# A change to a kernel

A Trainium2 kernel in Tile. Each change is traced through the code before it is run; then its result is given, and at the end why.

## The inputs

From the reference program:

~~~python
D_MODEL = 1024
BATCH = 1
SEQ = 256
DEPTH = 2
HEAD_DIM = 64
N_HEADS = D_MODEL // HEAD_DIM
MOBA_HEADS = N_HEADS // 2
DIL_HEADS = N_HEADS - MOBA_HEADS
MOBA_BLOCK = 256
MOBA_TOPK = 3
MOBA_QCHUNK = 16
DIL_PAIRS = ((128, 1), (512, 4), (2048, 16))
DIL_BLOCK = 128
NSA_HEADS = N_HEADS
NSA_GROUPS = 4
NSA_HPG = NSA_HEADS // NSA_GROUPS
NSA_CMP_LEN = 32
NSA_CMP_STRIDE = 16
NSA_CMP_HIDDEN = 2 * HEAD_DIM
NSA_SEL_BLOCK = 64
NSA_SEL_TOPN = 16
NSA_WINDOW = 512
NSA_WIN_BLOCK = 128
NSA_QCHUNK = 32
NSA_FORCE = 1.0e6
REL_BUCKETS = 32
REL_MAX_DIST = 2048
FFN_HIDDEN = -((-8 * D_MODEL) // (3 * 256)) * 256
PLE_DIM = 256
N_EVEN = (DEPTH + 1) // 2
N_ODD = DEPTH // 2
RMS_EPS = 1e-6
ATTN_SCALE = HEAD_DIM ** -0.5
F32 = jnp.float32
N_HEADS_2 = 8
N_KV_HEADS = 2
ATTN_WIDTH = N_HEADS_2 * HEAD_DIM
KV_WIDTH = N_KV_HEADS * HEAD_DIM
WINDOW = 128
BLOCK = 128
ROPE_DIM = HEAD_DIM // 4
ROPE_THETA = 500000.0
CONV_WIDTH = D_MODEL - ATTN_WIDTH
CONV_K = 3
N_EXPERT_GROUPS = 4
def setup_inputs(seed=0):
    out = dict(first_inputs(seed))
    for name, value in second_inputs(seed + 1).items():
        if name != "x":
            out[name + "_2"] = value
    return out
def setup_inputs(seed=0):
    import zlib
    import numpy as np
    out = dict(_drawn_inputs(seed))
    spreads = {}
    factors = {'norm_mix': 5.418,
     'norm_ffn': 2.821,
     'norm_ple': 8.0,
     'qn_moba': 8.0,
     'kn_moba': 8.0,
     'qn_dil': 8.0,
     'kn_dil': 8.0,
     'qn_nsa': 8.0,
     'kn_cmp': 8.0,
     'kn_slc': 8.0,
     'kn_win': 8.0,
     'cmp_k_pos': 7.999,
     'cmp_k_b1': 8.0,
     'cmp_k_b2': 8.0,
     'cmp_v_b1': 8.0,
     'cmp_v_b2': 5.48,
     'attn_sink_2': 8.0,
     'norm_attn_out_2': 4.325,
     'norm_conv_out_2': 4.967,
     'norm_ffn_2': 3.546,
     'b_router_group_2': 5.258,
     'b_router_expert_2': 4.737,
     'norm_final_2': 2.731}
    for name, (base, spread) in spreads.items():
        noise = np.random.default_rng([zlib.crc32(name.encode()), seed]).standard_normal(out[name].shape)
        drawn = base * np.exp(spread * noise) if base else spread * noise
        out[name] = jnp.asarray(drawn.astype(out[name].dtype))
    for name, factor in factors.items():
        out[name] = (out[name] * factor).astype(out[name].dtype)
    return out
~~~

## The kernel

This version passes the check below. Parts that the changes do not touch are left out, as marked.

~~~python
import math
from contextlib import ExitStack
import numpy as np
import concourse.bass as bass
import concourse.tile as tile
from concourse import mybir
from concourse._compat import with_exitstack
F32 = mybir.dt.float32
F32R = mybir.dt.float32r
BF16 = mybir.dt.bfloat16
I32 = mybir.dt.int32
AF = mybir.ActivationFunctionType
ALU = mybir.AluOpType
AX = mybir.AxisListType
S = 256
# ... lines 16 to 26 left out
def _constants():
    p = np.arange(128)
    t = np.arange(S).reshape(2, 128).T
# ... lines 30 to 60 left out
def _cols(a):
    return a.reshape(-1, 128).T
# ... lines 63 to 94 left out
class Ring:
# ... lines 96 to 121 left out
    def get(self, key):
        self.pump()
        return self.tiles[key]
    def done(self, key):
        del self.tiles[key]
        self.live.pop(key).remove(key)
        self.pump()
class Split:
    def __init__(self, nc, ring, size):
        self.nc, self.ring, self.size = nc, ring, size
        self.jobs, self.at, self.made, self.free, self.low, self.pools = [], {}, {}, [], [], []
        self.second = nc.vector
# ... lines 134 to 140 left out
    def make(self, spare=0):
# ... lines 142 to 151 left out
        src = view(self.ring.get(key))
# ... lines 153 to 155 left out
        vh, vl = hi[:, :int(np.prod(shape))], lo[:, :int(np.prod(shape))]
        if len(shape) == 2:
            vh = vh.rearrange("p (a b) -> p a b", a=shape[0])
            vl = vl.rearrange("p (a b) -> p a b", a=shape[0])
        self.nc.scalar.copy(vh, src)
        self.made[name] = (vh, vl)
        self.low.append((self.second, vl, src, vh, key if last else None))
        return True
    def lows(self):
        for eng, vl, src, vh, key in self.low:
            eng.tensor_sub(vl, src, vh)
            if key:
                self.ring.done(key)
# ... lines 169 to 172 left out
    def get(self, job, ahead=True):
        while job not in self.made:
            assert self.make(), job
        if ahead:
            self.pump()
        self.lows()
        return self.made[job]
    def done(self, job):
        self.free[self.at[job]] = True
class Side:
    def __init__(self):
        self.jobs = []
    def later(self, n, fn):
        self.jobs.append([n, None, fn])
    def spawn(self, gen):
        self.step([0, gen, None])
    def step(self, job):
# ... lines 190 to 193 left out
        try:
            job[0] = next(gen)
# ... lines 196 to 206 left out
    def drain(self):
        while self.jobs:
            self.tick()
@with_exitstack
def tile_kernel(ctx: ExitStack, tc: tile.TileContext, x, out, cat, sat, stop=None):
    nc = tc.nc
    ctx.enter_context(tc.manual_schedule())
    const = ctx.enter_context(tc.tile_pool(name="const", bufs=1))
# ... lines 215 to 229 left out
    side = Side()
    XH, XL = (const.tile([128, 2, 8, 128], F32R, name="x" + n) for n in "hl")
    RB = 5
    ring = Ring(nc)
    ring.room(ctx.enter_context(tc.tile_pool(name="ring", bufs=RB, reuse_waits="tile")), RB)
    EXP, SILU = "natural_log_exp_and_others", "silu_and_others"
    nc.scalar.preload_act_table_set(EXP)
    def acc():
        return ps_a.tile([128, 512], F32, name="acc", tag="acc")
# ... lines 239 to 244 left out
    def rs(ss, scale, n, rows=128, bias=None, parts=False):
# ... lines 246 to 248 left out
        nc.scalar.activation(r, ss, AF.Ln, scale=scale, bias=bias)
        nc.vector.tensor_scalar(v, ss, scale, bias, ALU.mult, ALU.add)
        nc.scalar.activation(r, r, AF.Exp, scale=-0.5)
# ... lines 252 to 261 left out
    def mm3(o, lh, ll, rh, rl, start, stop):
        nc.tensor.matmul(o, lh, rh, start=start, stop=False)
        nc.tensor.matmul(o, lh, rl, start=False, stop=False)
        nc.tensor.matmul(o, ll, rh, start=False, stop=stop)
    class Norm:
        def __init__(self, gain, to=None, low=None):
# ... lines 268 to 282 left out
        def turn(self, t, raw=False):
# ... lines 284 to 294 left out
            for c in range(4):
                nc.scalar.activation(to[c], pts[0][:, f_[c]], AF.Copy, scale=self.gain[:, c:c + 1])
# ... lines 297 to 328 left out
    def in_hybrid(l, nm, skew):
        sp = split2 if l else split
        o = [[acc(), acc()] for _ in range(2)]
        seq = [("q", l, i) for i in range(4096 // sp.size)] + [("kv", l, i) for i in range(2048 // sp.size)]
        def piece(t, i):
            vh, vl = sp.get(seq[i])
            n = int(vh.shape[1])
            for c in range(n):
                k = n * seq[i][2] + c
                mm3(o[t][i >= 4096 // sp.size][:, :int(vh.shape[2])], XH[:, t, k], XL[:, t, k], vh[:, c, :], vl[:, c, :], k == 0, k == 7)
            if t:
                sp.done(seq[i])
# ... lines 341 to 349 left out
    def plan_hybrid(l):
        w, wo = x["w_in_2"][l], x["w_out_2"][l]
        sp = split2 if l else split
# ... lines 353 to 381 left out
    with ExitStack() as c1:
# ... lines 383 to 391 left out
        split = Split(nc, ring, 1024)
        split.room(pool("split", SB), SB)
        def plan_rows(name, w, nk, blocks=None):
            n1 = int(w.shape[1])
            for b in blocks or range((n1 + 511) // 512):
                lo = 512 * b
                wd = min(512, n1 - lo)
                for half in range((nk + 3) // 4):
                    kk = min(4, nk - 4 * half)
                    src = w[512 * half:512 * half + 128 * kk, lo:lo + wd].rearrange("(k p) n -> p k n", p=128)
                    if name == "ab" and b == 0:
                        ring.add((name, b, half), [(1024 * i, (2, wd), src[:, 2 * i:2 * i + 2, :]) for i in range(2)])
                    else:
                        ring.add((name, b, half), [(0, (kk, wd), src)])
                    for q in range(kk // 2):
                        split.add((name, b, 2 * half + q), (name, b, half),
                                  lambda t, q=q, kk=kk, wd=wd: t[:, :kk * wd].rearrange("p (k n) -> p k n", k=kk)[:, 2 * q:2 * q + 2, :],
                                  2 * q + 2 == kk)
        def plan_chunks(name, w, c2):
            ring.add((name, "t", c2), [(0, (2, 1024), w[256 * c2:256 * c2 + 256, :].rearrange("(k p) n -> p k n", p=128))])
            for s2 in range(2):
                split.add((name, 2 * c2 + s2), (name, "t", c2), lambda t, s2=s2: t[:, 1024 * s2:1024 * s2 + 1024], s2 == 1)
        def plan_rest(i):
            plan_rows(f"pp{i}", x["w_ple_proj"][i], 2)
            n = F // 128
            for j2 in range(n // 2):
                for nm in ("gate", "up"):
                    w = x["w_ffn_" + nm][i]
                    ring.add((nm, i, j2), [(0, (8, 256), w[:, 256 * j2:256 * j2 + 256].rearrange("(k p) n -> p k n", p=128))])
                ring.add(("d", i, j2), [(0, (2, 1024), x["w_ffn_down"][i][256 * j2:256 * j2 + 256, :].rearrange("(k p) n -> p k n", p=128))])
            def down(j):
                split.add(("d", i, j), ("d", i, j // 2), lambda t, s2=j % 2: t[:, 1024 * s2:1024 * s2 + 1024], j % 2 == 1)
            for j in range(n):
                for nm in ("gate", "up"):
                    split.add((nm, i, j), (nm, i, j // 2),
                              lambda t, s2=j % 2: t.rearrange("p (k n) -> p k n", k=8)[:, :, 128 * s2:128 * s2 + 128], j % 2 == 1)
                if 0 < j <= n - LATE:
                    down(j - 1)
            for j in range(n - LATE, n):
                down(j)
            plan_rows(f"pg{i}", x["w_ple_gate"][i], 8)
        plan_rows("ab", x["w_in_ab"][0], 8, [0, 1, 3, 4, 2, 5])
        for c2 in range(4):
            plan_chunks("oab", x["w_out_ab"][0], c2)
        plan_rest(0)
        plan_rows("nsa", x["w_in_nsa"][0], 8, [2])
        plan_rows("nsa", x["w_in_nsa"][0], 8, [3])
        for n in "kv":
            ring.add("w1" + n, [(0, (16, 128), x[f"cmp_{n}_w1"][0].rearrange("(j p) n -> p j n", p=128))])
        plan_rows("nsa", x["w_in_nsa"][0], 8, [0, 4])
        ring.add("gates", [(0, (8, 48), x["w_in_nsa"][0][:, 2560:2608].rearrange("(k p) n -> p k n", p=128))])
        split.add("gates", "gates", lambda t: t[:, :384].rearrange("p (k n) -> p k n", k=8), True)
        plan_rows("nsa", x["w_in_nsa"][0], 8, [1])
        for c2 in range(4):
            plan_chunks("onsa", x["w_out_nsa"][0], c2)
        plan_rest(1)
        for l in range(2):
            plan_hybrid(l)
            plan_moe(l)
        def proj(name, b, nq, pair=None, skew=None, mid=None, bank=acc, ahead=True):
            o = [bank(), bank()]
            xh, xl = pair or (XH, XL)
            def piece(q, t):
                vh, vl = split.get((name, b, q), ahead)
                for c in range(2):
                    k = 2 * q + c
                    mm3(o[t], xh[:, t, k], xl[:, t, k], vh[:, c, :], vl[:, c, :], k == 0, k == 2 * nq - 1)
            if skew:
                for t in range(2):
                    for q in range(nq):
                        if q == nq - 1 and t == 0:
                            skew()
                        if q == nq - 1 and t and mid:
                            mid()
                        piece(q, t)
                        if t:
                            split.done((name, b, q))
                        if q % 2:
                            side.tick()
                    yield t, o[t]
                return
            for q in range(nq):
                for t in range(2):
                    piece(q, t)
                split.done((name, b, q))
                side.tick()
            yield 0, o[0]
# ... lines 479 to 492 stand in the diff
                w = r[:, t * nh:t * nh + nh].unsqueeze(2).to_broadcast([128, nh, 64])
                if double:
                    for j in range(2):
                        nc.vector.tensor_mul(qn.rearrange("p (h j d) -> p h j d", h=nh, j=2)[:, :, j], v, w)
                else:
# ... lines 498 to 506 stand in the diff
                for c in range(n):
                    nc.tensor.transpose(pt[:, 128 * c:128 * c + 128], qn[t][:, 128 * c:128 * c + 128], ident)
                nc.scalar.activation(dst[:, :, 128 * t:128 * t + 128], pt[:, :128 * n].rearrange("p (c n) -> p c n", c=n), AF.Copy, scale=scale)
                yield 0
        def att_scores(sc, qT, kT, hp, kp):
            for lo, qs, n in ((0, slice(128, 256), 256), (256, slice(0, 128), 128)):
                for j in range(2):
                    r = slice(64 * j, 64 * j + 64)
                    nc.tensor.matmul(sc[j][:, lo:lo + n], qT[r, hp, qs], kT[r, kp, 0:n], start=True, stop=True)
        def att_bias(sc, T, hp):
            p = ptile([128, 2, 384], F32, "p", bufs=3)
            m = small.tile([128, 4], F32, name="m", tag="m")
            for j in range(2):
                nc.vector.tensor_tensor_reduce(out=p[:, j, 0:256], in0=sc[j][:, 0:256], in1=T[:, 2 * hp + j, :], scale=1.0,
                                               scalar=-3.0e38, op0=ALU.add, op1=ALU.max, accum_out=m[:, j:j + 1])
                nc.vector.tensor_tensor_reduce(out=p[:, j, 256:384], in0=sc[j][:, 256:384], in1=T[:, 2 * hp + j, 128:256], scale=1.0,
                                               scalar=-3.0e38, op0=ALU.add, op1=ALU.max, accum_out=m[:, 2 + j:3 + j])
            nm = small.tile([128, 4], F32, name="nm", tag="nm")
            nc.vector.tensor_scalar(nm, m, -1.0, None, ALU.mult)
            return p, nm
        def att_exp(p, nm):
            l = small.tile([128, 4], F32, name="l", tag="l")
            for j in range(2):
                nc.scalar.activation(p[:, j, 0:256], p[:, j, 0:256], AF.Exp, bias=nm[:, j:j + 1], accum_out=l[:, j:j + 1])
                nc.scalar.activation(p[:, j, 256:384], p[:, j, 256:384], AF.Exp, bias=nm[:, 2 + j:3 + j], accum_out=l[:, 2 + j:3 + j])
            return l
        def att_scale(p, l, gate):
            r = small.tile([128, 4], F32, name="r", tag="r")
            nc.vector.reciprocal(r, l)
            if gate is not None:
                nc.vector.tensor_mul(r, r, gate)
            for j in range(2):
                nc.vector.tensor_scalar(p[:, j, 0:256], p[:, j, 0:256], r[:, j:j + 1], None, ALU.mult)
                nc.vector.tensor_scalar(p[:, j, 256:384], p[:, j, 256:384], r[:, 2 + j:3 + j], None, ALU.mult)
        def att_transpose(pa, pb, p):
            for j in range(2):
                nc.tensor.transpose(pa[:, 256 * j:256 * j + 128], p[:, j, 256:384], ident)
                nc.tensor.transpose(pa[:, 256 * j + 128:256 * j + 256], p[:, j, 0:128], ident)
            for j in range(2):
                nc.tensor.transpose(pb[:, 128 * j:128 * j + 128], p[:, j, 128:256], ident)
        def att_take(pa, pb):
            ta = ptile([128, 2, 256], F32, "ta", tag="qn", bufs=4)
            tb = ptile([128, 2, 128], F32, "tb", bufs=3)
            nc.scalar.copy(ta, pa.rearrange("p (j n) -> p j n", j=2))
            nc.vector.tensor_copy(tb, pb[:, 0:256].rearrange("p (j n) -> p j n", j=2))
            return ta, tb
        def att_values(o, ta, tb, v, first, last):
            for j in range(2):
                nc.tensor.matmul(o[64 * j:64 * j + 64, :], v[0][j], ta[:, j, :], start=first, stop=False, skip_group_check=True)
            for j in range(2):
                nc.tensor.matmul(o[64 * j:64 * j + 64, 128:256], v[1][j], tb[:, j, :], start=False, stop=last, skip_group_check=True)
        def bias_tiles(rows):
            tiles = {}
            def get(q):
                for i in range(q, min(q + 2, len(rows))):
                    if i not in tiles:
                        tiles[i] = ptile([128, 4, 256], F32, "T")
                        src = bass.AP(tensor=rows_d.tensor, offset=rows_d.offset + rows[i] * 128 * 384 + 127, ap=[[383, 128], [128 * 384, 4], [1, 256]])
                        nc.gpsimd.dma_start(tiles[i], src)
                return tiles[q]
            return get
        class Attention:
            def __init__(self, units, T, end, mid, extra=None):
                self.units, self.T, self.end, self.mid, self.extra = units, T, end, mid, extra
                self.p, self.m, self.l, self.taken = {}, {}, {}, []
            def hold(self):
                self.sc = [wps(), wps()]
                self.pa, self.pbo = wps(), wps()
                held.extend([self.pa, self.pbo])
            def scores(self, u):
                if u < len(self.units):
                    att_scores(self.sc, *self.units[u][:4])
            def bias(self, u):
                if u < len(self.units):
                    hp = self.units[u][2]
                    self.p[u], self.m[u] = att_bias(self.sc, self.T(hp // 2), hp % 2)
            def expo(self, u):
                if u < len(self.units):
                    self.l[u] = att_exp(self.p[u], self.m[u])
            def scale(self, u):
                if u < len(self.units):
                    att_scale(self.p[u], self.l[u], self.units[u][4])
            def values(self, u):
                if u < 0 or not self.units[u][7]:
                    return
                hp, o = self.units[u][2], self.pbo[:, 256:512]
                for i, (v, ta, tb) in enumerate(self.taken):
                    att_values(o, ta, tb, v, i == 0, i == len(self.taken) - 1 and not self.extra)
                self.taken = []
                if self.extra:
                    self.extra(hp, o)
                self.end(hp, o)
            def start(self):
                for u in range(2):
                    self.scores(u)
                    if u:
                        self.scale(u - 1)
                    self.bias(u)
                    self.expo(u)
                    yield 2
                self.scores(2)
            def run(self):
                n = len(self.units)
                for u in range(n):
                    self.scale(u + 1)
                    split.pump(1)
# ... lines 613 to 618 left out
                    self.taken.append((self.units[u][5],) + att_take(self.pa, self.pbo))
                    side.tick()
                self.values(n - 1)
                held.clear()
        def att_out(c, o):
            o = o.rearrange("p (t n) -> p t n", t=2)
            nc.scalar.copy(XH[:, :, c, :], o)
            nc.vector.tensor_sub(XL[:, :, c, :], o, XH[:, :, c, :])
        class OutProj:
            def __init__(self, name):
                self.name, self.o = name, None
            def chunk(self, c, ts=(0, 1), ahead=True):
                if self.o is None:
                    self.o = [[acc(), acc()] for _ in range(2)]
                vh, vl = split.get((self.name, c), ahead)
                for t in ts:
                    for b in range(2):
                        bs = slice(512 * b, 512 * b + 512)
                        mm3(self.o[t][b], XH[:, t, c], XL[:, t, c], vh[:, bs], vl[:, bs], c == 0, c == 7)
                if ts[-1] == 1:
                    split.done((self.name, c))
            def finish(self, nxt):
                for t in range(2):
                    self.chunk(7, (t,), False)
                add_tiles((0, 1), self.o, nxt)
        def ple_inputs(i, pp):
            pin = ptile([128, 2, 256], F32, "pin", bufs=1)
            nc.gpsimd.dma_start(pin, x["p"][i, 0].rearrange("(t p) d -> p t d", p=128))
            yield 2
            pp.extend(ptile([128, 2, 2, 128], F32R, "p" + n, bufs=1) for n in "hl")
            for t in range(2):
                pt = wps()
                for c in range(2):
                    nc.tensor.transpose(pt[:, 128 * c:128 * c + 128], pin[:, t, 128 * c:128 * c + 128], ident)
                v = pt[:, 0:256].rearrange("p (c n) -> p c n", c=2)
                nc.scalar.copy(pp[0][:, t], v)
                nc.vector.tensor_sub(pp[1][:, t], v, pp[0][:, t])
                yield 0
        def ple_product(i, b, pp, pv):
            for t, o in proj(f"pp{i}", b, 1, pp, bank=wps, ahead=False):
                pv[b, t] = keep.tile([128, 512], F32, name="pv", tag="pv", bufs=4)
                nc.scalar.copy(pv[b, t], o)
        def ffn(i, nm, nxt):
            down = [[acc(), acc()] for _ in range(2)]
            n = F // 128
            acts = {}
            def emit_down(j, ts):
                ah, al = acts[j]
                vh, vl = split.get(("d", i, j))
                for t in ts:
                    s_ = slice(128 * t, 128 * t + 128)
                    for b in range(2):
                        bs = slice(512 * b, 512 * b + 512)
                        mm3(down[t][b], ah[:, s_], al[:, s_], vh[:, bs], vl[:, bs], j == 0, j == n - 1)
                if ts[-1] == 1:
                    split.done(("d", i, j))
            for j in range(n):
                gu = wps()
                for c, wn in enumerate(("gate", "up")):
                    vh, vl = split.get((wn, i, j))
                    for k in range(8):
                        mm3(gu[:, 256 * c:256 * c + 256], vh[:, k, :], vl[:, k, :], XH[:, :, k], XL[:, :, k], k == 0, k == 7)
                    split.done((wn, i, j))
# ... lines 682 to 692 left out
                side.tick()
# ... lines 694 to 702 left out
        def ple(i, nm, pv, nxt):
            for b in range(2):
                split.second = nc.gpsimd if b else nc.vector
# ... lines 706 to 714 left out
            split.second = nc.vector
        rows_d = dram.tile([24, 128, 384], F32, name="rows_d")
        cbias = keep.tile([128, 2, 16, 16], F32, name="cbias")
        def bias_rows():
# ... lines 719 to 726 left out
            yield 3
# ... lines 728 to 734 left out
        def block_bias():
            hotc = [ptile([128, 16, 128], F32, "hotc", tag=tag, bufs=1) for tag in ("qT", "kT")]
            for i in range(2):
                nc.gpsimd.dma_start(hotc[i][:32].rearrange("p a b -> p (a b)"), x["hot"][:, 256 + 2048 * i:2304 + 2048 * i])
            yield 0
# ... lines 740 to 745 left out
            yield 0
        nm = Norm(M["nm0"], XH, XL)
        ring.pump(1)
        nc.sync.dma_start(h[:, 1], x["x"][0, 128:256, :])
        with Phase("mixer0"):
            ring.pump(2)
            side.spawn(bias_rows())
# ... lines 753 to 758 left out
            split.pump(2)
            split.lows()
# ... lines 761 to 763 left out
            gq = ptile([128, 2], F32, "gq", bufs=1)
            for i, (a, b) in enumerate((("qn_moba", "kn_moba"), ("qn_dil", "kn_dil"))):
                nc.vector.tensor_scalar(gq[:, i:i + 1], M[a], M[b], 0.125, ALU.mult, ALU.mult)
            qT = ptile([128, 8, S], F32, "qT", bufs=1)
            kT = ptile([128, 8, S], F32, "kT", bufs=1)
            V = ptile([128, 2, D], F32, "V", bufs=1)
            T = bias_tiles([0, 4, 16, 20])
            pp, pv = [], {}
            for n, (b, dst, mx, scale) in enumerate(((0, qT, 0, gq[:, 0:1]), (1, kT, 0, 1.0), (3, qT, 1, gq[:, 1:2]), (4, kT, 1, 1.0))):
                o = proj2("ab", b, 4, skew=None if n else lambda: nm.turn(1))
                side.spawn(heads(o, 8, False, dst[:, 4 * mx:4 * mx + 4], scale))
            T(0)
            outp = OutProj("oab")
            units = []
            for hp in range(8):
                vv = [[V[:, t, 128 * hp + 64 * j:128 * hp + 64 * j + 64] for j in range(2)] for t in range(2)]
                units.append((qT, kT, hp, hp, None, vv, True, True))
            att = Attention(units, T, att_out, lambda u: u > 1 and outp.chunk(u - 2, ahead=False))
            for mx in range(2):
                if mx:
                    side.drain()
                    att.hold()
                    side.spawn(att.start())
                    side.spawn(ple_inputs(0, pp))
                o = proj2("ab", 2 + 3 * mx, 4, ahead=not mx)
                for t in range(2):
                    nc.scalar.copy(V[:, t, 512 * mx:512 * mx + 512], o[t])
            side.drain()
            att.run()
            bb = block_bias()
            next(bb)
            nm = Norm(M["nf0"], XH, XL)
            outp.chunk(6)
            ple_product(0, 0, pp, pv)
            outp.finish(nm)
            ple_product(0, 1, pp, pv)
            nm.turn(0)
            next(bb)
            nm.turn(1)
        def rest(i, nm, after):
            with Phase(f"rest{i}"):
                split.room(Phase.now, MORE, ("nsa", 2, 0) if i == 0 else None)
                nxt = Norm(M[f"np{i}"], XH, XL)
# ... lines 807 to 812 left out
                split.pools.pop(0)
                return qkv
        if stop != "mix0":
            nxt = Norm(M["nm1"], XH, XL)
            rest(0, nm, nxt)
            nm = nxt
        def compress(n, src, at, use):
# ... lines 820 to 833 left out
            yield 1
            w1 = ring.get("w1" + n).rearrange("p (j n) -> p j n", j=16)
# ... lines 836 to 838 left out
            ring.done("w1" + n)
# ... lines 840 to 848 left out
            nc.scalar.activation(w, w, AF.Exp, scale=-2.0 * math.sqrt(2.0 / math.pi))
# ... lines 850 to 852 left out
            yield 2
# ... lines 854 to 857 left out
            yield from use(r)
        def nsa(nm, nxt):
            T = bias_tiles([0, 4, 8, 12])
# ... lines 861 to 863 left out
            def use_k(kc):
# ... lines 865 to 871 left out
                yield 1
# ... lines 873 to 877 left out
            def use_v(vc):
                yield 1
# ... lines 880 to 885 left out
            kvt = ptile([128, 2, 8, 128], F32, "kvt", tag="qT", bufs=1)
            o = proj2("nsa", 2, 4, skew=lambda: nm.turn(1))
# ... lines 888 to 892 left out
            side.later(1, lambda: side.spawn(compress("k", kv, 0, use_k)))
            side.later(3, lambda: side.spawn(compress("v", kv, 4, use_v)))
            def keys(o, name, gain):
                kT = ptile([128, 4, S], F32, name, bufs=1)
                return kT, heads(o, 4, True, kT, gain)
            def values(o, name):
                v = ptile([128, 2, 256], F32, name, bufs=1)
                for t in range(2):
                    nc.scalar.copy(v[:, t], o[t][:, 256:512])
                return v
            o3 = proj2("nsa", 3, 4)
            vs = values(o3, "vs")
            ksT, st = keys(o3, "ksT", M["kn_slc"])
            side.spawn(st)
            qT = ptile([128, 8, S], F32, "qT", bufs=1)
            gq = ptile([128, 1], F32, "gq", bufs=1)
            nc.vector.tensor_scalar(gq, M["qn_nsa"], 0.125, None, ALU.mult)
            o = proj2("nsa", 0, 4)
            side.spawn(heads(o, 8, False, qT[:, 0:4], gq))
            split.second = nc.gpsimd
            o = proj2("nsa", 4, 4)
            vw = values(o, "vw")
            kwT, st = keys(o, "kwT", M["kn_win"])
            side.spawn(st)
            ge = ptile([128, 2, 48], F32, "ge", bufs=1)
            gt = ptile([48, S], F32, "gt", tag="sq")
            gates = ptile([128, 3, 8, 4], F32, "gates", bufs=1)
            gc = ptile([128, 2, 16], F32, "gcm", bufs=1)
            def gate_steps(po):
                nc.vector.tensor_scalar(gt, po, -80.0, None, ALU.max)
                nc.scalar.activation(gt, gt, AF.Exp, scale=-1.0)
                nc.vector.tensor_scalar(gt, gt, 1.0, None, ALU.add)
                yield 1
                pt = wps()
                for t in range(2):
                    nc.tensor.transpose(pt[:, 48 * t:48 * t + 48], gt[:, 128 * t:128 * t + 128], ident[:48, :48])
                nc.vector.reciprocal(ge, pt[:, 0:96].rearrange("p (t n) -> p t n", t=2))
                for t in range(2):
                    for j in range(2):
                        nc.vector.tensor_copy(gates[:, :, :, 2 - 2 * t + j], ge[:, t].rearrange("p (hp j b) -> p j b hp", j=2, b=3)[:, j])
                    nc.vector.tensor_scalar(gc[:, t], ge[:, t].rearrange("p (h b) -> p b h", b=3)[:, 0], C["valid"][:, t:t + 1], None, ALU.mult)
            vh, vl = split.get("gates")
            po = acc()[:48, 0:256]
            for k in range(8):
                mm3(po, vh[:, k, :], vl[:, k, :], XH[:, :, k], XL[:, :, k], k == 0, k == 7)
            split.done("gates")
            side.spawn(gate_steps(po))
            T(0)
            ptc = ptile([128, 2, S], F32, "ptc", bufs=1)
            def blocks(hh):
                pt = wps()
                for t in range(2):
                    for i in range(4):
                        hp = 4 * hh + i
                        nc.tensor.matmul(pt[:, 128 * t + 32 * i:128 * t + 32 * i + 32], qT[:, hp, 128 * t:128 * t + 128], kc2[:, hp // 2, :], start=True, stop=True)
                pc = ptile([128, 2, 8, 16], F32, "pc", tag="sq")
                mx = small.tile([128, 2, 8], F32, name="cmx", tag="cmx", bufs=2)
                nc.vector.tensor_add(pc, pt[:, 0:256].rearrange("p (t h c) -> p t h c", t=2, c=16), cbias[:, :, 8 * hh:8 * hh + 8])
                nc.vector.tensor_reduce(out=mx, in_=pc, axis=AX.X, op=ALU.max)
                nc.vector.tensor_sub(pc, pc, mx.unsqueeze(3).to_broadcast([128, 2, 8, 16]))
                nc.scalar.activation(pc, pc, AF.Exp)
                yield 0
                nc.vector.tensor_reduce(out=mx, in_=pc, axis=AX.X, op=ALU.add)
                nc.vector.reciprocal(mx, mx)
                nc.vector.tensor_mul(mx, mx, gc[:, :, 8 * hh:8 * hh + 8])
                nc.vector.tensor_mul(pc, pc, mx.unsqueeze(3).to_broadcast([128, 2, 8, 16]))
                yield 0
                pt = wps()
                for t in range(2):
                    nc.tensor.transpose(pt[:, 128 * t:128 * t + 128], pc[:, t].rearrange("p h c -> p (h c)"), ident)
                nc.scalar.copy(ptc[:, hh], pt[:, 0:256])
            def extra(hp, o):
                for j in range(2):
                    nc.tensor.matmul(o[64 * j:64 * j + 64, :], vcz[:, hp // 4, (2 * hp + j) % 8, :], ptc[:, hp // 4, :],
                                     start=False, stop=True, skip_group_check=True)
            pp, pv = [], {}
            outp = OutProj("onsa")
            units = []
            for hp in range(8):
                g = hp // 2
# ... lines 973 to 990 stand in the diff
            ple_product(1, 0, pp, pv)
            outp.finish(nxt)
            ple_product(1, 1, pp, pv)
            nxt.turn(0)
            nxt.turn(1)
            return pv
        first = ("mix0", "ffn0", "ple0")
        if stop not in first:
            with Phase("mixer1"):
                nxt = Norm(M["nf1"], XH, XL)
                pv = nsa(nm, nxt)
                nm = nxt
        if stop not in first + ("mix1",):
            nxt = Norm(M["m20"], XH, XL)
            qkv = rest(1, nm, nxt)
            nm = nxt
    RING2, RING3, SPLIT2, SPLIT3, MID = 5, 5, 6, 6, 0
    split2.spare = 0
    with ExitStack() as c2:
        const2 = c2.enter_context(tc.tile_pool(name="const2", bufs=1, reuse_waits="tile"))
        cst2 = const2.tile([128, int(x["cst2"].shape[1])], F32, name="cst2")
        sm2 = const2.tile([128, int(x["sm2"].shape[1])], F32, name="sm2")
        C.update((k, cst2[:, a:b]) for k, (a, b) in cat[1].items())
        M.update((k, sm2[:, a:b]) for k, (a, b) in sat[1].items())
        nc.gpsimd.dma_start(cst2, x["cst2"])
        nc.gpsimd.dma_start(sm2, x["sm2"])
        X = const2.tile([128, 2, 8, 128], F32, name="X")
        ring.room(c2.enter_context(tc.tile_pool(name="ring2", bufs=RING2, reuse_waits="tile")), RING2)
        ring.pump()
        def chunks(t, n):
            return t.rearrange("p (k n) -> p k n", k=n)
        def mixer(l, qkv, sq, yh, yl):
            qk = ptile([128, 2, 10, 64], F32, "qk", bufs=1)
            kd = ptile([128, 2, 2, 2, 64], F32, "kd", bufs=1)
            V = ptile([128, 2, 128], F32, "V", bufs=1)
            def take(t):
                q, kv = qkv[t]
                nc.scalar.copy(qk[:, t, 0:8], q.rearrange("p (h d) -> p h d", h=8))
                nc.vector.tensor_copy(qk[:, t, 8:10], kv[:, 0:128].rearrange("p (h d) -> p h d", h=2))
                nc.vector.tensor_copy(V[:, t], kv[:, 128:256])
                rt = ptile([128, 4, 10, 8], F32, "rt")
                cos = C["cos"][:, 8 * t:8 * t + 8].unsqueeze(1).to_broadcast([128, 10, 8])
                sin = C["sin"][:, 8 * t:8 * t + 8].unsqueeze(1).to_broadcast([128, 10, 8])
                x1, x2 = qk[:, t, :, 0:8], qk[:, t, :, 8:16]
                for i, (a, b) in enumerate(((x1, cos), (x2, sin), (x2, cos), (x1, sin))):
                    nc.vector.tensor_mul(rt[:, i], a, b)
                nc.vector.tensor_sub(x1, rt[:, 0], rt[:, 1])
                nc.vector.tensor_add(x2, rt[:, 2], rt[:, 3])
                for j in range(2):
                    nc.vector.tensor_copy(kd[:, t, :, j], qk[:, t, 8:10])
            for t in range(2):
                take(t)
            qT = ptile([128, 4, S], F32, "qT", bufs=1)
            kT = ptile([128, 2, S], F32, "kT", bufs=1)
            sink = M[f"sink{l}"]
            wm = C["wmask"].rearrange("p (t n) -> p t n", t=2)
            def parts(br, c, y, gain):
                if c == 0:
                    nc.scalar.activation(sq[:, br], y, AF.Square)
                else:
                    s_ = ptile([128, S], F32, "sqc")
                    nc.scalar.activation(s_, y, AF.Square)
                    nc.gpsimd.tensor_add(sq[:, br], sq[:, br], s_)
                g = gain[:, c:c + 1]
                nc.scalar.activation(yh[:, br, c], y, AF.Copy, scale=g)
                nc.vector.scalar_tensor_tensor(yl[:, br, c], y, g, yh[:, br, c], ALU.mult, ALU.subtract)
            def scores(hp):
                sc = [acc(), acc()]
                for t in range(2):
                    for j in range(2):
                        r = slice(64 * j, 64 * j + 64)
                        nc.tensor.matmul(sc[j][:, 256 * t:256 * t + 256], qT[r, hp, 128 * t:128 * t + 128], kT[r, hp // 2, :], start=True, stop=True)
                p = X.rearrange("p a k n -> p (a k n)").rearrange("p (u j t n) -> p u j t n", u=2, j=2, t=2)[:, hp % 2]
                m = small.tile([128, 2, 2], F32, name="m2", tag="m2")
                l_ = small.tile([128, 2, 2], F32, name="l2", tag="l2")
                e = small.tile([128, 2, 2], F32, name="e2", tag="e2")
                for j in range(2):
                    for t in range(2):
                        nc.vector.tensor_tensor_reduce(out=p[:, j, t], in0=sc[j][:, 256 * t:256 * t + 256], in1=wm[:, t], scale=1.0,
# ... lines 1070 to 1077 left out
            def scale(p, l_, e):
# ... lines 1079 to 1083 left out
            def turn(p):
                tk = []
                for kb in range(2):
                    pt = acc()
# ... lines 1088 to 1099 left out
            def attention():
                for t in range(2):
                    pt, pk = acc(), acc()
# ... lines 1103 to 1106 left out
                    nc.scalar.activation(qT[:, :, 128 * t:128 * t + 128], pt.rearrange("p (c n) -> p c n", c=4), AF.Copy, scale=0.125)
                    nc.vector.tensor_copy(kT[:, :, 128 * t:128 * t + 128], pk[:, :256].rearrange("p (c n) -> p c n", c=2))
                yield 0
                s = [scores(0)]
                yield 0
                s.append(scores(1))
                scale(*s[0])
                yield 0
                for hp in range(4):
                    tk = turn(s[hp][0])
                    if hp < 3:
                        scale(*s[hp + 1])
                    yield 0
                    values(hp, tk)
                    if hp < 2:
                        s.append(scores(hp + 2))
                        yield 0
            side.later(1, lambda: side.spawn(attention()))
            for c in range(4):
                pu, pb = wps(), wps()
                for nm, o in (("u", pu[:, 0:256]), ("c", pu[:, 256:512]), ("b", pb[:, 0:256])):
                    for q in range(2):
                        vh, vl = split2.get((nm, l, c, q))
                        for k in range(4):
                            mm3(o, vh[:, k, :], vl[:, k, :], XH[:, :, 4 * q + k], XL[:, :, 4 * q + k], q + k == 0, q + k == 4)
                        split2.done((nm, l, c, q))
                    side.tick()
# ... lines 1134 to 1143 left out
            side.drain()
        def out_mixer(l, sq, yh, yl, nxt, mid):
# ... lines 1146 to 1149 left out
            def piece(t, b, o, i):
                br, c = 1 - i // 4, i % 4
                vh, vl = split2.get(weights(b, i))
                s_ = slice(128 * t, 128 * t + 128)
                mm3(o[br], yh[:, br, c, s_], yl[:, br, c, s_], vh, vl, c == 0, c == 3)
                if t:
                    split2.done(weights(b, i))
# ... lines 1157 to 1173 left out
            for t, b, i in order:
                if i == 0:
                    o[t, b] = [acc(), acc()]
# ... lines 1177 to 1183 left out
        class Router:
# ... lines 1185 to 1190 left out
            def tile(self, t):
# ... lines 1192 to 1201 left out
                def top(o, a, b, m):
                    nc.vector.tensor_tensor_reduce(out=o, in0=a, in1=b, scale=1.0, scalar=-3.0e38, op0=ALU.add, op1=ALU.max, accum_out=m)
# ... lines 1204 to 1236 left out
            def place(self, t):
                pp = wps()
                mem = self.mem[:, t]
                nc.tensor.matmul(pp[:, 0:32], C["tri"], mem, start=True, stop=t == 0)
                if t:
                    nc.tensor.matmul(pp[:, 0:32], ones, self.mem[:, 0], start=False, stop=True)
                nc.vector.scalar_tensor_tensor(self.pos[:, t], pp[:, 0:32], 1.0, mem, ALU.add, ALU.mult)
            def most(self):
                pp = wps()
                for t in range(2):
                    nc.tensor.matmul(pp[:, 0:32], ones, self.mem[:, t], start=t == 0, stop=t == 1)
                most = ptile([1, 1], I32, "most", bufs=1)
                nc.vector.tensor_reduce(out=most, in_=pp[0:1, 0:32], axis=AX.X, op=ALU.max)
                return most
        def leftover(l, rt):
            n = nc.values_load(rt.most()[0:1, 0:1], min_val=0, max_val=S)
            with tc.If(n > SLOTS):
# ... lines 1254 to 1257 left out
                with tc.For_i(0, 32, 1) as e:
# ... lines 1259 to 1262 left out
                    for i, wn in enumerate(("w_expert_gate_2", "w_expert_up_2")):
# ... lines 1264 to 1270 left out
                        for t in range(2):
                            if i == 0:
                                nc.scalar.activation(a[t], o[t], AF.Silu, scale=rt.r[:, t:t + 1])
# ... lines 1274 to 1293 left out
        def split_tokens(rt, parts, t):
            xn = tmp.tile([128, D], F32, name="xn", tag="xn")
            nc.scalar.activation(xn, h[:, t], AF.Copy, scale=rt.r[:, t:t + 1])
# ... lines 1297 to 1299 left out
        def moe(l, nm, rt, parts, after):
# ... lines 1301 to 1320 left out
            def gather(q, one, wt, banks=None):
                xg = X.rearrange("p t k n -> p (t k n)").rearrange("p (k n) -> p k n", k=8) if q % 2 else ptile([128, 8, 256], F32, "xg", bufs=1)
                for k2 in range(4):
                    o = banks[k2] if banks else wps()
                    gather_bank(o, k2, one, (1,) if banks else (0, 1))
                    for k in (2 * k2, 2 * k2 + 1):
# ... lines 1327 to 1329 left out
                        else:
                            nc.scalar.activation(xg[:, k], ok, AF.Copy, scale=gain[:, k:k + 1])
# ... lines 1332 to 1338 left out
            def gate_up(e, xg):
                o = wps()
                for nm, lo in (("g", 0), ("w", 256)):
                    for hf in range(2):
                        w = chunks(ring.get((nm, l, e, hf)), 4)
# ... lines 1344 to 1348 left out
                        ring.done((nm, l, e, hf))
# ... lines 1350 to 1360 left out
            def down(pr, aTs):
                y = [wps(), wps()]
                for hf in range(2):
                    ws = [chunks(ring.get(("d", l, 2 * pr + ab, hf)), 2) for ab in range(2)]
# ... lines 1365 to 1369 left out
                    for ab in range(2):
                        ring.done(("d", l, 2 * pr + ab, hf))
# ... lines 1372 to 1384 left out
            banks = [acc() for _ in range(4)]
# ... lines 1386 to 1396 left out
            total = [[acc(), acc()] for _ in range(2)]
# ... lines 1398 to 1433 left out
        for l in range(2):
            if stop in ("mix0", "ffn0", "ple0", "mix1", "ffn1", "ple1") or (l == 1 and stop in ("hyb0", "moe0")):
                break
            with Phase(f"layer{l}"):
                rt = Router(l)
                nxt = Norm(M[f"f2{l}"], X)
                parts = [(XH[:, t], XL[:, t]) for t in range(2)]
# ... lines 1441 to 1465 left out
                nm = Norm(M["m21"], XH, XL)
# ... lines 1467 to 1485 left out
def kernel(**inputs):
    import concourse.bacc as _bacc
    from concourse.bass_utils import run_bass_kernel_spmd as _run
# ... lines 1489 to 1496 left out
~~~

## The check

Each version is built for the chip and then run in the instruction-level simulator with its race detector on. The run must end, and the outputs must be finite and agree with the reference within bounds. A version can fail by a data race, a semaphore race, a deadlock, NaN or inf, wrong values, a read of memory that it has not written, or a refusal by the build. The simulator fills memory that was never written with NaN and refuses most reads of bytes that still belong to an earlier tile. Tile gives a tile its slot at its first write; tiles of one tag take their slots in the order in which the code first writes them, while other ready work may be reordered; a deadlock over slots is found when the kernel is built.

## Change 1, to the kernel above

~~~diff
--- before.py
+++ after.py
@@ -479,14 +479,18 @@
             yield 1, o[1]
         def proj2(*a, **k):
             return [o for _, o in proj(*a, **k)]
-        def head_norm(o, nh, double=False):
+        def head_norm(o, nh, double=False, slow=False):
             ss = small.tile([128, 2, nh], F32, name="hss", tag=f"hss{nh}", bufs=2)
             for t in range(2):
                 sq = ptile([128, 512], F32, "sq")
                 nc.scalar.activation(sq[:, :64 * nh], o[t][:, :64 * nh], AF.Square)
                 nc.vector.tensor_reduce(out=ss[:, t], in_=sq[:, :64 * nh].rearrange("p (h d) -> p h d", h=nh), axis=AX.X, op=ALU.add)
+            if slow:
+                yield 0
             r = rs(ss.rearrange("p t h -> p (t h)"), 1.0 / 64, 2 * nh)
             res = []
+            if slow:
+                yield 0
             for t in range(2):
                 qn = ptile([128, 512], F32, "qn", bufs=4)
                 v = o[t][:, :64 * nh].rearrange("p (h d) -> p h d", h=nh)
@@ -498,9 +502,9 @@
                     nc.vector.tensor_mul(qn[:, :64 * nh].rearrange("p (h d) -> p h d", h=nh), v, w)
                 res.append(qn)
             return res
-        def heads(o, nh, double, dst, scale):
-            qn = head_norm(o, nh, double)
-            yield 2
+        def heads(o, nh, double, dst, scale, slow=False):
+            qn = yield from head_norm(o, nh, double, slow)
+            yield 0 if slow else 2
             n = int(dst.shape[1])
             for t in range(2):
                 pt = wps()
@@ -973,18 +977,31 @@
                 for b, (kT, v) in enumerate(((ksT, vs), (kwT, vw))):
                     vv = [[v[:, t, 64 * g:64 * g + 64]] * 2 for t in range(2)]
                     units.append((qT, kT, hp, g, gates[:, 1 + b, hp, :], vv, b == 0, b == 1))
-            att = Attention(units, T, att_out, lambda u: u > 3 and outp.chunk(u // 2 - 2, (u % 2,), False), extra)
+            att = Attention(units, T, att_out, lambda u: outp.chunk(u // 2 - 2, (u % 2,), False) if u > 3 else u < 2 and next(fill), extra)
             def second(o):
-                yield from heads(o, 8, False, qT[:, 4:8], gq)
+                yield from heads(o, 8, False, qT[:, 4:8], gq, True)
                 yield from blocks(1)
+                yield 1
+                yield from ple_inputs(1, pp)
+            def late_queries():
+                o = [acc(), acc()]
+                for q in range(4):
+                    vh, vl = split.get(("nsa", 1, q), q < 3)
+                    for t in range(2):
+                        for c in range(2):
+                            k = 2 * q + c
+                            mm3(o[t], XH[:, t, k], XL[:, t, k], vh[:, c, :], vl[:, c, :], k == 0, k == 7)
+                    split.done(("nsa", 1, q))
+                    if q == 3:
+                        side.later(1, lambda: side.spawn(second(o)))
+                    yield
+            side.spawn(blocks(0))
+            fill = late_queries()
+            side.drain()
             att.hold()
-            side.later(2, lambda: side.spawn(blocks(0)))
-            side.later(2, lambda: side.spawn(att.start()))
-            o = proj2("nsa", 1, 4, ahead=False)
+            for _ in att.start():
+                next(fill)
             split.second = nc.vector
-            side.drain()
-            side.later(1, lambda: side.spawn(second(o)))
-            side.later(3, lambda: side.spawn(ple_inputs(1, pp)))
             att.run()
             side.drain()
             outp.chunk(6)
~~~

### Trace

1. The diff in order.
- `head_norm` becomes a generator with two optional `yield 0` stops, one before `rs` and one after it. Tags: `hss8`, `sq`, `qn`, and the small tiles of `rs`.
- `heads` uses `yield from`, then yields 0 instead of 2 when `slow`.
- The `mid` callback calls `next(fill)` for u = 0 and 1.
- `second` goes slow and then runs `ple_inputs`.
- `late_queries` replaces `proj2("nsa", 1, 4)`: two `acc()` banks, XH/XL, and split jobs `("nsa",1,q)`.
- `blocks(0)` is spawned and drained before `att.hold()`. `att.start()` is now driven directly.

2. Do the non-slow users of `head_norm` still work? Its body now contains yields, and its only printed caller, `heads`, uses `yield from`. With slow False no yield is reached and `return res` delivers the list. `yield 0 if slow else 2` parses as a yield of the conditional value. Closed.

3. Does `fill` run out or stop short? `start()` yields twice (u=0,1), so the `for` calls `next(fill)` twice, for q=0 and q=1. Then `scores(2)` runs and the loop ends. `run()` calls the callback with u=0 and u=1, giving q=2 and q=3. The generator has four yields, so four calls raise no StopIteration. Each bank gets k=0 with start at q=0 and k=7 with stop at q=3. One mm3 stream per bank forms a single group. The attention matmuls and transposes between them go to `sc`, `pa` and `pbo`, which are other tiles, so no `first_mm` clears these bits. Closed.

4. Does attention output overwrite XH before the query projection reads it? Chunk 0 of XH is written by `att_out(0)`, through `values(1)`. `values(0)` returns at once because `units[0][7]` is `b == 1`, which is False. The ordinary place of `values(u-1)` puts `values(1)` in iteration 2. The q=3 read is in iteration 1, of k=6 and 7, and k=0 was read earlier. The order holds.

5. `blocks(0)` reads `qT[:, 0:4]`, `kc2`, `cbias` and `gc`. The four query heads 0 to 3, `compress` and `gate_steps` are side jobs spawned earlier. `side.drain()` ticks until all of them end. The later `extra(0)` finds `ptc[:, 0]` written. But can `blocks(0)` start before `gates` or `kc2` exist? `spawn` steps it immediately and its first stage reads `kc2`. `compress` was put on `later(1)` and has passed the ticks of three projections since then. `gc` is read only in the second stage, after `gate_steps` has had its tick. The exact count is in lines left out, and no fault shows.

6. Are the accumulator banks free for `OutProj`? It takes four `acc()` tiles at u=4, through chunk 0. The slow `head_norm` reads `o` last in its multiply stage. With the job due at the first tick, the stages are: squares at the end of u=1, `rs` at u=2, multiply at u=3. The banks have then had their last reader before u=4. The number of `acc` buffers is not printed, but this order leaves no later reader in the way.

7. Tag `qn` has 4 buffers, shared with `ta`. First writes around there: ta2, ta3, qn0, qn1, ta4, ta5, ta6, ta7. ta4 and ta5 take the slots of ta2 and ta3, released by `values(3)` in iteration 4. ta6 takes qn0's slot and ta7 takes qn1's, both after their transposes. No cycle there.

8. When is `qT[:, 4:8]` complete, and who reads it first? The units are two per hp, so hp=4 begins at u=8. `start` leaves scores 0, 1 and 2 issued, with bias done for 0 and 1. There is one pair of `sc` banks, so iteration u must take the bias of u+2 and then issue scores u+3. The left-out lines 613 to 618 hold this. They sit between `split.pump(1)` and `att_take`, so before `side.tick()`. Hence `scores(8)` is issued in iteration 5, before that iteration's tick.

9. Before the change, `later(1)` was set ahead of `run()`. If a count of 1 is due at the next tick: `head_norm` at the end of u=0, `yield 2` to the end of u=2 for t=0, and t=1 at the end of u=3. That is two ticks ahead of iteration 5. The other reading, with one extra tick per nonzero count, would put old t=1 at the end of u=5, after `scores(8)`. It does not fit the passing version, so the first reading stands.

10. Now the new version. q=3 is issued in the callback of u=1, and `later(1)` is due at the end of u=1 at the earliest. Stages: end u=1 squares, yield 0; end u=2 `rs`, yield 0; end u=3 multiply, yield 0; end u=4 transposes and the copy for t=0; end u=5 the copy for t=1. `dst[:, :, 128:256]` of heads 4 to 7 is therefore written after iteration 5's `scores(8)`.

11. What does `scores(8)` read? `att_scores` begins with `qs = slice(128, 256)`, so `qT[r, 4, 128:256]` is its first operand. That range has no earlier writer under the name `qT` in this phase. The tag `qT` has `bufs=1`, and its slot previously held `kvt`. Tile orders accesses from the traced order, so a write traced later becomes a write after the read and does not supply the data. The read meets bytes never written for this tile. Only a left-out `tick` that steps a freshly spawned job twice, or an extra tick in lines 613 to 618, would shift this by one.

12. Remaining places. `ple_inputs` now follows `blocks(1)`. Its `pp` is first used in `ple_product` after the drain, so it is complete. `ptc[:, 1]` is copied three ticks after the heads, at about u=8, ahead of `extra(4)` in iteration 10.

13. Weighing: banks, XH, the generator count and the `qn` tag all close. The one break is the second half of the late queries, traced one tick too late, after its first reader. It does not depend on engine timing and would be met as a read of unwritten or foreign bytes. The remaining doubt is the hidden body of `tick`. The forecast is a refused read in the simulator.

Verdict before the run: it reads memory that it has not written, or goes out of bounds (chance of passing: 35 in 100).

### Result

The version read memory that it had not written, or went out of bounds.

~~~text
RuntimeError: Attempt to read data for sbuf tensor qT_3919 (id: 602) accessed memory that's potentially conflicting with
  - kvt_3610 (line 327, id: 558)
~~~

## Trying a fix

Steps 10 and 11 found it. `qT_3919` is the tensor being read and `kvt_3610` the earlier tile of tag `qT`, `bufs=1`; its "line 327" belongs to `kvt`. The second half of heads 4 to 7 must be traced one tick sooner. Spawning `second` directly does that and keeps both slow stops.

~~~diff
--- before.py
+++ after.py
@@ -994,5 +994,5 @@
                     split.done(("nsa", 1, q))
                     if q == 3:
-                        side.later(1, lambda: side.spawn(second(o)))
+                        side.spawn(second(o))
                     yield
             side.spawn(blocks(0))
~~~

The squares are traced inside callback u=1. The ticks ending iterations 1 to 4 then likely carry `rs`, the multiplies and the two copies, ahead of `scores(8)` in iteration 5. The early stage takes no `wps()` bank. Of tag `qn`, `ta2`, `qn0`, `qn1` and `ta3` make four live tiles, exactly the limit. The remaining risk is the hidden body of `tick`, and a fault in the shifted `blocks(1)` or `ple_inputs`; both look smaller than the gain. Chance of passing: 80 in 100.

The patched version passed the check.

The run confirms that starting `second(o)` in callback u = 1 is enough; the patched version was not run on a chip. It cures the order: both copies come before their reader, with no wait added. It gives up only the delay before the squares. "one tick sooner" and the tile count rest on the left-out `tick` and lines 613 to 618; the pass shows neither. The printed lines show no second place to mend.

## Why change 1 failed

Tile orders accesses as traced: a write traced after a read is placed after it and cannot supply its data. Here a copy into `qT[:, 4:8]` was traced after a score matmul that reads it, so the matmul met bytes that `qT` had not yet written and that still belonged to `kvt`.

Before the change, all of `proj2("nsa", 1, 4)` was issued ahead of `att.run()`, `side.later(1, ...)` was set there too, and `head_norm` had no stops of its own. The copies into `qT[:, 4:8]` then came before the scores of hp = 4.

That the half of t = 1 was the late one is likely, since the message gives no range and `run` and `tick` are partly unprinted. A chip would be harmed too: the matmul would take stale `kvt` values as queries. That was not run.

The trace in hindsight. The forecast was right. Steps 8, 10 and 11 decided it. The message bears out the tile that was read and the earlier owner of its slot; it does not name the reading instruction. The indices 0 to 3 and 4 to 7, which steps 5 and 10 and the try call heads, are pairs of heads: `heads(o, 8, ...)` fills four chunks of two heads each. Step 8 rested on left-out lines for the place of `scores(8)`, and steps 9 and 10 on a guess about tick counts. The failing run supports a late write but not the exact iteration. The patched version passed with both slow stops kept and only the delayed start removed, which fits a shortfall of as little as one tick.

To carry over. When a producer is cut into side-job stages or started later, count the stages to the last write of each part of the tile against the first traced reader of that part. The number of buffers does not help: the read of a part that its tile has not yet written meets either memory never written or bytes of an earlier tile.
